# A change to a kernel

A Trainium2 kernel in Tile. Each change is traced through the code before it is run; then its result is given, and at the end why.

## The inputs

From the reference program:

~~~python
D_MODEL = 2048
BATCH = 1
SEQ = 512
DEPTH = 1
MEM_LEN = 256
MIX_W = D_MODEL
LRU_W = MIX_W // 4
LRU_BLOCKS = 4
LRU_CONV = 4
LRU_C = 8.0
ML_W = 3 * MIX_W // 8
ML_HEADS = 4
ML_DH = ML_W // ML_HEADS
ML_QKV_BLOCK = 4
ML_CONV = 4
ML_CHUNK = 128
MO_W = MIX_W - LRU_W - ML_W
MO_HEADS = 6
MO_DH = MO_W // MO_HEADS
MOBA_BLOCK = 256
MOBA_TOPK = 3
MOBA_Q_CHUNK = 16
XA_HEADS = 4
XA_DH = 128
XA_W = XA_HEADS * XA_DH
RMS_EPS = 1e-6
LN_EPS = 1e-5
NEG_INF = -1e30
SPLIT_SIZES = (LRU_W, LRU_W, ML_W, ML_W, ML_W, ML_HEADS, ML_HEADS, MO_W, MO_W, MO_W, MO_W)
IN_COLS = sum(SPLIT_SIZES)
SPLIT_POINTS = tuple(int(v) for v in np.cumsum(SPLIT_SIZES)[:-1])
N_MEM = 256
EPS = 1e-6
NEG = -1e30
POOL_WINDOWS = (2, 4, 8, 16)
POOL_GROUPS = 4
POOL_GW = D_MODEL // 8
POOL_W = POOL_GROUPS * POOL_GW
SWA_CONFIGS = ((128, 1), (512, 4), (2048, 16))
SWA_GROUPS = 3
SWA_HPG = 4
SWA_HEADS = SWA_GROUPS * SWA_HPG
HEAD_DIM = 128
SWA_QKV = SWA_HEADS * HEAD_DIM
BLK = 128
GLA_HEADS = 4
def setup_inputs(seed=0):
    out = dict(first_inputs(seed))
    for name, value in second_inputs(seed + 1).items():
        if name != "x":
            out[name + "_2"] = value
    return out
def setup_inputs(seed=0):
    import zlib
    import numpy as np
    out = dict(_drawn_inputs(seed))
    spreads = {}
    factors = {'lru_ba': 8.0,
     'lru_bx': 8.0,
     'ml_conv_b': 3.846,
     'ml_bi': 8.0,
     'ml_norm_g': 5.972,
     'xa_norm_g': 8.0,
     'mem_norm_g': 8.0,
     'g_mem_2': 8.0,
     'pool_scale_2': 21.849,
     'w_alpha_2': 4.757,
     'b_alpha_2': 8.0,
     'g_gla_2': 8.0,
     'w_br_swa_2': 3.183}
    for name, (base, spread) in spreads.items():
        noise = np.random.default_rng([zlib.crc32(name.encode()), seed]).standard_normal(out[name].shape)
        drawn = base * np.exp(spread * noise) if base else spread * noise
        out[name] = jnp.asarray(drawn.astype(out[name].dtype))
    for name, factor in factors.items():
        out[name] = (out[name] * factor).astype(out[name].dtype)
    return out
~~~

## The kernel

This version passes the check below. Parts that the changes do not touch are left out, as marked.

~~~python
from contextlib import ExitStack
import concourse.bass as bass
import concourse.tile as tile
from concourse import mybir
from concourse.masks import make_identity
from concourse._compat import with_exitstack
F32 = mybir.dt.float32
F32R = mybir.dt.float32r
I32 = mybir.dt.int32
AF = mybir.ActivationFunctionType
ALU = mybir.AluOpType
AX = mybir.AxisListType
P = 128
T = 512
D = 2048
KD = 16
BIG = 1e30
ML_H = 4
ML_DH = 192
MO_H = 6
SWA_HPG = 4
MO_SLOPES = [2.0 ** (-2.0 * (i + 1)) for i in range(4)] + [2.0 ** (-1.0), 2.0 ** (-3.0)]
SWA_SLOPES = [2.0 ** (-8.0 * (i + 1) / 12.0) for i in range(12)]
ISQ128 = 128.0 ** -0.5
PAR = {}
_n = 0
for _name, _c in [("mix_g", 16), ("lru_cw", 16), ("lru_cb", 4), ("lru_ba", 4), ("lru_bx", 4), ("lru_lam", 4),
                  ("ml_cw", 24), ("ml_cb", 6), ("ml_g", 6), ("xa_g", 16), ("mem_g", 16), ("fin_g", 16),
                  ("pre_g", 16), ("post_g", 16), ("mem2_g", 16), ("b_merge", 64), ("pool_s", 8),
                  ("b_alpha", 4), ("g_gla", 8)]:
    PAR[_name] = (_n, _c)
    _n += _c
NPAR = _n
@with_exitstack
def kernel_body(ctx: ExitStack, tc: tile.TileContext, I: dict, out: bass.AP, dbg=None):
    nc = tc.nc
    dbg = dbg or {}
    cst = ctx.enter_context(tc.tile_pool(name="cst", bufs=1))
    wp = ctx.enter_context(tc.tile_pool(name="wp", bufs=2))
    hs = ctx.enter_context(tc.tile_pool(name="hs", bufs=1))
    io = ctx.enter_context(tc.tile_pool(name="io", bufs=2))
    dr = ctx.enter_context(tc.tile_pool(name="dr", bufs=1, space=bass.MemoryType.DRAM))
    lin = ctx.enter_context(tc.tile_pool(name="lin", bufs=3, space=bass.MemoryType.PSUM))
    mx = ctx.enter_context(tc.tile_pool(name="mx", bufs=3, space=bass.MemoryType.PSUM))
    tp = ctx.enter_context(tc.tile_pool(name="tp", bufs=2, space=bass.MemoryType.PSUM))
    LD = nc.sync
    ST = nc.sync
    def mxp():
        return mx.tile([P, T], F32, tag="mx", name="mx")
    def tpp():
        return tp.tile([P, T], F32, tag="tp", name="tp")
    ident = cst.tile([P, P], F32, name="ident")
    make_identity(nc, ident)
    ones = cst.tile([P, P], F32, name="ones")
    nc.vector.memset(ones, 1.0)
    par = cst.tile([P, NPAR], F32, name="par")
    LD.dma_start(par, I["cpar"])
    def pc(name, j=0, n=1):
        o = PAR[name][0] + j
        return par[:, o:o + n]
    hpar = cst.tile([P, 96], F32, name="hpar")
    HPO = {}
    o = 0
    for name in ("lru_ba", "lru_bx", "b_merge", "pool_s", "ml_g", "g_gla"):
        n = PAR[name][1]
        HPO[name] = o
        nc.vector.tensor_scalar_mul(hpar[:, o:o + n], pc(name, 0, n), 0.5)
        o += n
    gg = cst.tile([P, KD], F32, name="gg")
    nc.vector.tensor_tensor(gg, pc("fin_g", 0, KD), pc("pre_g", 0, KD), op=ALU.mult)
    def hc(name, j):
        return hpar[:, HPO[name] + j:HPO[name] + j + 1]
    dm = cst.tile([P, T], F32, name="dm")
    nc.gpsimd.iota(dm, pattern=[[1, T]], base=-384, channel_multiplier=-1, allow_small_or_imprecise_dtypes=True)
    dw = cst.tile([P, 256], F32, name="dw")
    nc.gpsimd.tensor_copy(dw, dm[:, 256:512])
    nc.gpsimd.affine_select(dm, dm, pattern=[[-1, T]], compare_op=ALU.is_ge, fill=-BIG, base=384, channel_multiplier=1)
    nc.gpsimd.affine_select(dw, dw, pattern=[[-1, 256]], compare_op=ALU.is_ge, fill=-BIG, base=128, channel_multiplier=1)
    nc.gpsimd.affine_select(dw, dw, pattern=[[1, 256]], compare_op=ALU.is_ge, fill=-BIG, base=0, channel_multiplier=-1)
    d32 = cst.tile([P, P], F32, name="d32")
    nc.gpsimd.affine_select(d32.rearrange("p (a b) -> p a b", b=32),
                            dm[:, 384:512].rearrange("p (a b) -> p a b", b=32),
                            pattern=[[32, 4], [0, 32]], compare_op=ALU.is_ge, fill=-BIG, base=31,
                            channel_multiplier=-1)
    def reset_mask(pool, tag, parts, chunk, bufs=1):
        t = pool.tile([P, T], F32, tag=tag, name=f"r{chunk}", bufs=bufs)[:parts]
        nc.gpsimd.memset(t, 1.0)
        nc.gpsimd.memset(t.rearrange("p (a b) -> p a b", b=chunk)[:, :, 0:1], 0.0)
        return t
    def split_tiles():
        return (wp.tile([P, 1024], F32R, tag="whi", name="whi", bufs=2),
                wp.tile([P, 1024], F32R, tag="wlo", name="wlo", bufs=2))
    def split_w(src, n):
        hi, lo = split_tiles()
        split_to(hi[:, :n], lo[:, :n], src)
        return hi, lo
    def load_w(src):
        raw = wp.tile([P, 2048], F32, tag="raw", name="raw", bufs=3)
        LD.dma_start(raw[:, :src.shape[1]], src)
        return raw
    def split_to(hi, lo, src):
        nc.scalar.copy(hi, src)
        nc.vector.tensor_tensor(lo, src, hi.bitcast(F32), op=ALU.subtract)
    class Plain:
        def __init__(self, tiles, per=4):
            self.t, self.per = tiles, per
        def hi(self, kt):
            return self.t[kt // self.per][:, 0, kt % self.per]
        def lo(self, kt):
            return self.t[kt // self.per][:, 1, kt % self.per]
    def slot(i, shape, dt=F32, name="sl"):
        return hs.tile(shape, dt, tag=f"s{i}", name=f"{name}{i}")
    def plain(slots):
        return Plain([slot(i, [P, 2, 4, T], F32R, "h") if isinstance(i, int) else i for i in slots])
    def mm3(ps, whi, wlo, H, kt, first, last):
        nc.tensor.matmul(ps, whi, H.hi(kt), start=first, stop=False)
        nc.tensor.matmul(ps, whi, H.lo(kt), start=False, stop=False)
        nc.tensor.matmul(ps, wlo, H.hi(kt), start=False, stop=last)
    def linp():
        return lin.tile([P, T], F32, tag="lin", name="lin")
    def proj_T(units, nk, H, evac):
        ct = 0
        ps = None
        for u in units:
            raw = load_w(u)
            for hf in range(2):
                whi, wlo = split_w(raw[:, hf * 1024:(hf + 1) * 1024], 1024)
                for b in range(8):
                    kt = (hf * 8 + b) % nk
                    if kt == 0:
                        ps = linp()
                    s = slice(b * P, (b + 1) * P)
                    mm3(ps, whi[:, s], wlo[:, s], H, kt, kt == 0, kt == nk - 1)
                    if kt == nk - 1:
                        evac(ct, ps)
                        ct += 1
    def proj_K(units, H, k0, nk, evac):
        for ct in range(units.shape[0]):
            raw = load_w(units[ct])
            ps = linp()
            i = 0
            while i < nk:
                n = min(nk - i, (nk + 1) // 2 if nk > 8 else nk)
                whi, wlo = split_w(raw[:, i * P:(i + n) * P], n * P)
                for b in range(n):
                    s = slice(b * P, (b + 1) * P)
                    mm3(ps, whi[:, s], wlo[:, s], H, k0 + i + b, i + b == 0, i + b == nk - 1)
                i += n
            evac(ct, ps)
    SM = ("a", "b", "s2", "s1", "s4", "s3", "d")
    HSRC = {"s1": ("c", "d", ALU.add), "s2": ("s1", "a", ALU.subtract), "s3": ("a", "c", ALU.subtract),
            "s4": ("b", "s2", ALU.subtract)}
    WSRC = {"a": "11", "b": "21", "s2": "t2", "s3": "t3", "s1": "t1", "s4": "22", "d": "t4"}
    WSUM = {"t1": ("12", "11"), "t2": ("22", "t1"), "t3": ("22", "12"), "t4": ("21", "t2")}
    MDST = {"a": (("11", None), ("21", None)), "b": (("11", "11"),), "s2": (("21", "21"),), "s1": (("22", "21"),),
            "s4": (("12", "22"),), "s3": (("21", "21"), ("22", "22")), "d": (("21", "21"),)}
    class Combos:
        def __init__(self):
            self.t = {m: slot(i, [P, 2, 8, 256], F32R, "c") for i, m in enumerate(SM)}
        def fill(self, part, m):
            for v in ("s1", "s2") if m == "s2" else (m,):
                if v in HSRC and (v, m) != ("s1", "s1"):
                    x, y, op = HSRC[v]
                    for kg in range(2):
                        eng = nc.gpsimd if kg else nc.vector
                        eng.tensor_tensor(part[v][kg], part[x][kg], part[y][kg], op=op)
            for kg in range(2):
                ks = slice(4 * kg, 4 * kg + 4)
                split_to(self.t[m][:, 0, ks], self.t[m][:, 1, ks], part[m][kg])
        def put(self, k, h1, h2, buf):
            part = {"a": h1[:, :256], "c": h1[:, 256:], "b": h2[:, :256], "d": h2[:, 256:]}
            for m, (x, y, op) in HSRC.items():
                part[m] = buf()
                nc.gpsimd.tensor_tensor(part[m], part[x], part[y], op=op)
            return [(self.t[m][:, 0, k], self.t[m][:, 1, k], part[m]) for m in SM]
        @staticmethod
        def scale(xs, g, rb, kgs):
            for kg in kgs:
                for j in range(4):
                    x, gc = xs[kg][:, j], g(4 * kg + j)
                    if j % 2:
                        nc.vector.scalar_tensor_tensor(x, x, gc, rb, op0=ALU.mult, op1=ALU.mult)
                    else:
                        nc.scalar.activation(x, x, AF.Copy, scale=gc)
                        eng = nc.gpsimd if j else nc.vector
                        eng.tensor_tensor(x, x, rb, op=ALU.mult)
    def proj_S(units, C, fns, lead=None):
        for pr in range(0, len(units), 2):
            r1, r2 = load_w(units[pr]), load_w(units[pr + 1])
            part = {"11": r1[:, :1024], "21": r1[:, 1024:], "12": r2[:, :1024], "22": r2[:, 1024:]}
            ct = [ev_tile() for _ in range(2)]
            cc = {f"{t + 1}{j + 1}": fns[pr + j].half(ct[j], t) for j in range(2) for t in range(2)}
            f1, f2 = fns[pr].src, fns[pr + 1].src
            for m in SM:
                if lead:
                    lead(m)
                v = WSRC[m]
                for nm in ("t1", "t2") if m == "s2" else (v,):
                    if nm in WSUM and nm not in part:
                        x, y = WSUM[nm]
                        part[nm] = part[y] if nm == "t4" else wp.tile([P, 1024], F32, tag="ws", name="ws")
                        nc.gpsimd.tensor_tensor(part[nm], part[x], part[y], op=ALU.subtract)
                whi, wlo = split_w(part[v], 1024)
                ps = linp()[:, :256]
                h = C.t[m]
                for k in range(8):
                    s = slice(k * P, (k + 1) * P)
                    nc.tensor.matmul(ps, whi[:, s], h[:, 0, k], start=(k == 0), stop=False)
                    nc.tensor.matmul(ps, whi[:, s], h[:, 1, k], start=False, stop=False)
                    nc.tensor.matmul(ps, wlo[:, s], h[:, 0, k], start=False, stop=(k == 7))
                for o, x in MDST[m]:
                    p = f1(ps) if o in ("11", "21") else f2(ps)
                    if x is None:
                        nc.scalar.copy(cc[o], p)
                    else:
                        nc.vector.tensor_tensor(cc[o], cc[x], p, op=ALU.add)
            for j in range(2):
                fns[pr + j].finish(ct[j])
    def narrow(raw, n, C, scratch):
        def pack(src, i):
            t = scratch(i, [P, 8, 2 * n], F32R)
            split_to(t[:, :, :n], t[:, :, n:], src)
            return t
        w1, w2 = raw[:, 0:8], raw[:, 8:16]
        df = scratch(3, [P, 8, n], F32)
        nc.vector.tensor_tensor(df, w2, w1, op=ALU.subtract)
        p1, p2, p3 = pack(w1, 0), pack(w2, 1), pack(df, 2)
        ps = linp()
        for t, terms in enumerate((((p1, "a"), (p2, "b")), ((p1, "s1"), (p3, "d")))):
            i = 0
            for pk, m in terms:
                for k in range(8):
                    for q in range(2):
                        nc.tensor.matmul(ps[:2 * n, t * 256:(t + 1) * 256], pk[:, k], C.t[m][:, q, k],
                                         start=(i == 0), stop=(i == 31))
                        i += 1
        return ps[:2 * n]
    def sub(units, a, b):
        return [units[i] for i in range(a, b)]
    scr = {}
    def spill(name, src, view=None):
        d = dr.tile([src.shape[0], T], F32, tag=name, name=name)
        scr[name] = d
        ST.dma_start(d, src)
        if name in dbg:
            nc.gpsimd.dma_start(dbg[name], src)
    def ev_tile():
        return io.tile([P, T], F32, tag="ev", name="ev", bufs=4)
    flip = [0]
    def copy_any(dst, src):
        flip[0] ^= 1
        if flip[0]:
            nc.scalar.copy(dst, src)
        else:
            nc.vector.tensor_copy(dst, src)
    rr = None
    def rescale(t):
        if rr is not None:
            nc.vector.tensor_tensor(t, t, rr, op=ALU.mult)
    def rescale_perm(t, perm):
        if rr is not None:
            tv = t if perm is None else t.rearrange("p (c l) -> p c l", c=perm)
            rv = rr if perm is None else rr.rearrange("p (l c) -> p c l", c=perm)
            nc.vector.tensor_tensor(tv, tv, rv, op=ALU.mult)
    class Raw:
        def __init__(self, name, perm=None):
            self.name, self.perm = name, perm
        def half(self, t, i):
            if self.perm is None:
                return t[:, i * 256:(i + 1) * 256]
            n = 256 // self.perm
            return t.rearrange("p (c l) -> p c l", c=self.perm)[:, :, i * n:(i + 1) * n]
        def src(self, ps):
            return ps if self.perm is None else ps.rearrange("p (l c) -> p c l", c=self.perm)
        def finish(self, t):
            rescale_perm(t, self.perm)
            spill(self.name, t)
    class Silu2(Raw):
        def finish(self, t):
            rescale(t)
            th = io.tile([P, T], F32, tag="th", name="th")
            nc.scalar.activation(th, t, AF.Tanh, scale=0.5)
            nc.vector.scalar_tensor_tensor(t, th, 1.0, t, op0=ALU.add, op1=ALU.mult)
            spill(self.name, t)
    class Tanh(Raw):
        def __init__(self, name, bias):
            super().__init__(name)
            self.bias = bias
        def finish(self, t):
            rescale(t)
            nc.scalar.activation(t, t, AF.Tanh, scale=0.5, bias=self.bias)
            spill(self.name, t)
    def ld_stage(src, n=T):
        t = io.tile([P, T], F32, tag="st", name="st")
        LD.dma_start(t[:, :n], src)
        return t
    def ld_mix(src, parts=P):
        t = mp.tile([P, T], F32, tag="mst", name="mst", bufs=2)[:parts]
        LD.dma_start(t, src)
        return t
    def y_tile():
        return mp.tile([P, T], F32, tag="yo", name="yo", bufs=2)
    class Sq:
        def __init__(self, pool, n=T, tag="acc", bufs=2, eng=None):
            self.n, self.c, self.late = n, 0, None
            self.eng = [eng] if eng else [nc.vector, nc.gpsimd]
            self.a = [pool.tile([P, T], F32, tag=tag, name="acc", bufs=bufs)[:, :n] for _ in self.eng]
        def flush(self):
            if self.late:
                k, q = self.late
                self.eng[k].tensor_tensor(self.a[k], self.a[k], q, op=ALU.add)
                self.late = None
        def add(self, src, scale=1.0, eng=None, late=False):
            self.flush()
            k = self.c % len(self.eng)
            if self.c < len(self.eng):
                nc.scalar.activation(self.a[k], src, AF.Square, scale=scale)
            else:
                q = io.tile([P, T], F32, tag="th", name="sq")[:, :self.n]
                if eng:
                    eng.tensor_tensor(q, src, src, op=ALU.mult)
                else:
                    nc.scalar.activation(q, src, AF.Square, scale=scale)
                self.late = k, q
                if not late:
                    self.flush()
            self.c += 1
        def mean_sq(self, dst_ps, col):
            self.flush()
            m = len(self.a)
            for i in range(self.n // P):
                for k in range(m):
                    nc.tensor.matmul(dst_ps[:, col + i:col + i + 1], self.a[k][:, i * P:(i + 1) * P], ones[:, 0:1],
                                     start=(k == 0), stop=(k == m - 1))
    def rsqrt(r, x, t, n, scale, bias):
        nc.vector.tensor_scalar(t, x, scale, bias, op0=ALU.mult, op1=ALU.add)
        nc.scalar.activation(r, t, AF.Sqrt)
        nc.vector.reciprocal(r, r)
        nc.vector.scalar_tensor_tensor(t, t, -0.5, r, op0=ALU.mult, op1=ALU.mult)
        nc.vector.tensor_tensor(t, t, r, op=ALU.mult)
        nc.vector.scalar_tensor_tensor(r, t, 1.5, r, op0=ALU.add, op1=ALU.mult)
    def rstd_of(ms_ps, col, nt):
        r = io.tile([P, 8], F32, tag="rst", name="rst", bufs=4)
        rsqrt(r[:, 4:4 + nt], ms_ps[:, col:col + nt], r[:, :nt], nt, 1.0 / D, 1e-6)
        return r[:, 4:4 + nt]
    def bcast_cols(cols, nt, pool, tag, bufs=1):
        pb = mxp()
        for i in range(nt):
            dg = io.tile([P, P], F32, tag="dg", name="dg", bufs=2)
            nc.vector.tensor_scalar_mul(dg, ident, cols[:, i:i + 1])
            nc.tensor.matmul(pb[:, i * P:(i + 1) * P], ones, dg, start=True, stop=True)
        rb = pool.tile([P, nt * P], F32, tag=tag, name="rb", bufs=bufs)
        nc.scalar.copy(rb, pb[:, :nt * P])
        return rb
    def load_H(H, names):
        for kt, nm in enumerate(names):
            s = ld_stage(scr[nm])
            split_to(H.hi(kt), H.lo(kt), s)
    class MemKV:
        def __init__(self, src, g, wk_units, wv_units, pre):
            self.src, self.g, self.units, self.pre = src, g, (wk_units, wv_units), pre
            self.d = [dr.tile([P, 1024], F32, tag=f"{pre}{k}", name=f"{pre}{k}") for k in range(2)]
        def unit(self, kind, u, pv, buf):
            if kind == 0 and u == 0:
                self.sq = Sq(io, 256, "ev", 4)
            mraw = load_w(self.src[:, 4 * u:4 * u + 4].rearrange("p a b -> p (a b)"))
            raw = load_w(self.units[kind][u])
            for hf in range(2):
                ab = []
                for b in range(2):
                    x = mraw[:, (2 * hf + b) * 256:(2 * hf + b + 1) * 256]
                    gc = pc(self.g, 4 * u + 2 * hf + b)
                    t = buf(2 * hf + b, F32R).rearrange("p (a b) -> p a b", a=2)
                    mhi, mlo = t[:, 0], t[:, 1]
                    ab.append((mhi, mlo))
                    nc.scalar.activation(mhi, x, AF.Copy, scale=gc)
                    nc.vector.scalar_tensor_tensor(mlo, x, gc, mhi.bitcast(F32), op0=ALU.mult, op1=ALU.subtract)
                    if kind == 0:
                        self.sq.add(x)
                whi, wlo = split_w(raw[:, hf * 1024:(hf + 1) * 1024], 1024)
                for b, (mhi, mlo) in enumerate(ab):
                    kt = 4 * u + 2 * hf + b
                    s = slice(b * T, (b + 1) * T)
                    for r in range(2):
                        rs = slice(r * P, (r + 1) * P)
                        nc.tensor.matmul(pv[r], mhi[:, rs], whi[:, s], start=(kt == 0), stop=False)
                        nc.tensor.matmul(pv[r], mhi[:, rs], wlo[:, s], start=False, stop=False)
                        nc.tensor.matmul(pv[r], mlo[:, rs], whi[:, s], start=False, stop=(kt == KD - 1))
        def finish(self, kind, pv):
            if kind == 0:
                ms = tpp()
                self.sq.mean_sq(ms, 0)
                self.rs = cst.tile([P, 2], F32, tag="mrs", name="mrs")
                nc.vector.tensor_copy(self.rs, rstd_of(ms, 0, 2))
            d = self.d[kind]
            for r in range(2):
                t = io.tile([P, T], F32, tag="th", name="kvt")
                nc.scalar.activation(t, pv[r], AF.Copy, scale=self.rs[:, r:r + 1])
                if kind == 0:
                    pt = tpp()
                    for h in range(4):
                        nc.tensor.transpose(pt[:, h * P:(h + 1) * P], t[:, h * P:(h + 1) * P], ident)
                    nc.scalar.copy(t, pt)
                    ST.dma_start(d.rearrange("p (h b) -> p h b", h=4)[:, :, r * P:(r + 1) * P], t.rearrange("p (h b) -> p h b", h=4))
                else:
                    ST.dma_start(d[:, r * T:(r + 1) * T], t)
        def part(self, kind, buf, ps=linp):
            pv = [ps() for _ in range(2)]
            for u in range(4):
                self.unit(kind, u, pv, buf)
            self.finish(kind, pv)
    def ld_kv(pool, kv):
        kT = pool.tile([P, 4, 256], F32, tag="x4a", name="akT")
        LD.dma_start(kT.rearrange("p a b -> p (a b)"), kv[0])
        vN = [ld_stage(kv[1][:, r * T:(r + 1) * T]) for r in range(2)]
        return kT, vN
    S0 = ExitStack()
    kp_ = S0.enter_context(tc.tile_pool(name="kp0", bufs=1))
    xs = [kp_.tile([P, 4, T], F32, name=f"xc{i}") for i in range(2)]
    xl = slot(6, [P, 8, T], name="xl")
    xs += [xl[:, 0:4], xl[:, 4:8]]
    cs = slot(5, [P, 4, 4, 256], name="cs")
    halves = lambda c, t: [xs[c + i][:, :, t * 256:(t + 1) * 256] for i in range(2)]
    part = {"a": halves(0, 0), "c": halves(0, 1), "b": halves(2, 0), "d": halves(2, 1), "s1": [cs[:, 0], cs[:, 1]],
            "s2": [cs[:, 2], cs[:, 3]], "s3": halves(0, 0), "s4": [cs[:, 2], cs[:, 3]]}
    sq = Sq(io, T, "ev", 4)
    for i in range(8):
        j = 2 * (i % 2)
        LD.dma_start(xs[i // 2][:, j:j + 2], I["xT"][:, 2 * i:2 * i + 2])
        for k in range(2):
            sq.add(xs[i // 2][:, j + k], eng=nc.vector if i % 2 and k else None)
    ms = tpp()
    sq.mean_sq(ms, 0)
    rb = bcast_cols(rstd_of(ms, 0, 4), 4, io, "ev", 4)
    C = Combos()
    def lead(m):
        if m in ("a", "b"):
            C.scale(xs, lambda kt: pc("mix_g", kt), rb, (0, 1) if m == "a" else (2, 3))
        if m == "d":
            for i in range(2):
                dc = xs[i][:, :, 256:]
                (nc.gpsimd.tensor_copy if i else nc.scalar.copy)(dc, part["d"][i])
            part["d"] = halves(0, 1)
        C.fill(part, m)
    mkv = MemKV(I["memT"], "mem_g", I["xa_wk"], I["xa_wv"], "xkv")
    mkv.part(0, lambda i, dt: kp_.tile([P, T], dt, tag="kv", name="kv"))
    wl1 = I["w_in"]
    proj_S(sub(wl1, 0, 2), C, [Raw("mo_q0"), Raw("mo_k0")], lead)
    S0.close()
    PA = ExitStack()
    mp = PA.enter_context(tc.tile_pool(name="mp", bufs=1))
    def log1p_exp_neg_abs(u, a, z):
        nc.vector.scalar_tensor_tensor(a, z, -1.0, z, op0=ALU.mult, op1=ALU.max)
        nc.scalar.activation(a, a, AF.Exp, scale=-1.0)
        nc.vector.tensor_scalar_add(u, a, 1.0)
        nc.vector.scalar_tensor_tensor(a, u, -1.0, a, op0=ALU.add, op1=ALU.subtract)
        nc.scalar.activation(u, u, AF.Ln)
        nc.vector.tensor_tensor(u, u, a, op=ALU.subtract)
    XW = T + 3
    def mtile(tag, shape=None, name=None, bufs=1):
        return mp.tile(shape or [P, XW], F32, tag=tag, name=name or tag, bufs=bufs)
    def mlstm_gates():
        row = lambda tag: mtile(tag)[0:4, :T]
        ig, z, lf, b, e, tmp = (row(t) for t in ("oq", "ok", "ovN", "opT", "osc0", "osc1"))
        M = cst.tile([P, T], F32, tag="rr", name="mM")[0:4]
        gb = mp.tile([4, 2], F32, name="gb")
        LD.dma_start(gb, I["ml_b"])
        for j, (t, o) in enumerate(((ig, 0), (z, 4))):
            lo = ld_mix(scr["ml_if"][8 + o:12 + o], 4)
            LD.dma_start(t, scr["ml_if"][o:o + 4])
            nc.vector.scalar_tensor_tensor(t, t, gb[:, j:j + 1], lo, op0=ALU.add, op1=ALU.add)
        log1p_exp_neg_abs(lf, tmp, z)
        nc.vector.scalar_tensor_tensor(lf, z, 0.0, lf, op0=ALU.min, op1=ALU.subtract)
        r128 = reset_mask(mp, "mst", 4, P, 2)
        nc.vector.tensor_tensor_scan(b, r128, lf, 0.0, op0=ALU.mult, op1=ALU.add)
        nc.vector.tensor_tensor(e, ig, b, op=ALU.subtract)
        sint, wt = lf, z
        mprev = mp.tile([4, 8], F32, name="mprev")
        nc.vector.memset(mprev[:, 0:1], 0.0)
        for c in range(4):
            s = slice(c * P, (c + 1) * P)
            nc.vector.tensor_tensor_scan(M[:, s], e[:, s], e[:, s], mprev[:, c:c + 1], op0=ALU.max, op1=ALU.max)
            nc.scalar.activation(sint[:, s], M[:, s], AF.Exp, scale=-1.0, bias=mprev[:, c:c + 1])
            if c < 3:
                last = slice(c * P + P - 1, c * P + P)
                nc.vector.tensor_tensor(mprev[:, c + 1:c + 2], M[:, last], b[:, last], op=ALU.add)
                nc.vector.tensor_scalar_mul(mprev[:, 4 + c:5 + c], M[:, last], -1.0)
                nc.scalar.activation(wt[:, s], e[:, s], AF.Exp, bias=mprev[:, 4 + c:5 + c])
        emm = ig
        nc.vector.tensor_tensor(emm, b, M, op=ALU.add)
        nc.scalar.activation(emm, emm, AF.Exp, scale=-1.0)
        ct = tpp()
        for c in range(4):
            s = slice(c * P, (c + 1) * P)
            for q, src in enumerate((e, sint, emm, wt)):
                if q == 3 and c == 3:
                    continue
                nc.tensor.transpose(ct[:, (c * 4 + q) * 4:(c * 4 + q) * 4 + 4], src[:, s], ident[0:4, 0:4])
        col = mp.tile([P, 4, 4, 4], F32, name="mcol")
        colf = col.rearrange("p c q h -> p (c q h)")
        nc.vector.tensor_copy(colf[:, 0:60], ct[:, 0:60])
        wk = mp.tile([P, 3, 4], F32, name="mwk")
        nc.vector.tensor_scalar_mul(wk, col[:, 0:3, 3, :], float(ML_DH) ** -0.5)
        so = tpp()
        sd = mp.tile([4, 3, 4], F32, name="msd")
        for c in range(3):
            nc.vector.tensor_scalar_mul(sd[:, c], ident[0:4, 0:4], sint[:, c * P + P - 1:c * P + P])
            nc.tensor.matmul(so[:, c * 4:c * 4 + 4], ones[0:4], sd[:, c], start=True, stop=True)
        sold = mp.tile([P, 3, 4], F32, name="msold")
        nc.vector.tensor_copy(sold.rearrange("p c h -> p (c h)"), so[:, 0:12])
        return dict(col=col, wk=wk, sold=sold, M=M)
    def to_N(src, dst):
        pt = tpp()
        for c in range(4):
            nc.tensor.transpose(pt[:, c * P:(c + 1) * P], src[:, c * P:(c + 1) * P], ident)
        nc.scalar.copy(dst, pt)
        return dst.rearrange("p (a b) -> p a b", a=4)
    def moba_head(h):
        qT, kT = mtile("oq")[:, :T], mtile("ok")[:, :T]
        LD.dma_start(qT, scr[f"mo_q{h}"])
        LD.dma_start(kT, scr[f"mo_k{h}"])
        vN = to_N(ld_mix(scr[f"mo_v{h}"]), mtile("ovN")[:, :T])
        po = mxp()
        for i in range(4):
            n = (i + 1) * P
            sp = mxp()
            nc.tensor.matmul(sp[:, :n], qT[:, i * P:(i + 1) * P], kT[:, :n], start=True, stop=True)
            sc = mtile(f"osc{i % 2}")
            nc.vector.scalar_tensor_tensor(sc[:, :n], dm[:, 384 - i * P:T], MO_SLOPES[h] / ISQ128, sp[:, :n], op0=ALU.mult, op1=ALU.add)
            m = mp.tile([P, 4], F32, tag="om", name="om", bufs=2)
            nc.vector.reduce_max(m[:, 0:1], sc[:, :n], axis=AX.X)
            nc.vector.tensor_scalar_mul(m[:, 1:2], m[:, 0:1], -ISQ128)
            nc.scalar.activation(sc[:, :n], sc[:, :n], AF.Exp, scale=ISQ128, bias=m[:, 1:2], accum_out=m[:, 2:3])
            nc.vector.reciprocal(m[:, 3:4], m[:, 2:3])
            nc.vector.tensor_scalar_mul(sc[:, :n], sc[:, :n], m[:, 3:4])
            pt = tpp()
            for j in range(i + 1):
                nc.tensor.transpose(pt[:, j * P:(j + 1) * P], sc[:, j * P:(j + 1) * P], ident)
            pT = mtile("opT")
            nc.scalar.copy(pT[:, :n], pt[:, :n])
            for j in range(i + 1):
                nc.tensor.matmul(po[:, i * P:(i + 1) * P], vN[:, j], pT[:, j * P:(j + 1) * P], start=(j == 0), stop=(j == i))
        z = ld_mix(scr[f"mo_z{h}"])
        y = y_tile()
        nc.vector.scalar_tensor_tensor(y, po, 0.5, z, op0=ALU.mult, op1=ALU.mult)
        spill(f"y_mo{h}", y)
    for h in range(MO_H):
        f = [Raw(f"mo_q{h}"), Raw(f"mo_k{h}"), Raw(f"mo_v{h}"), Silu2(f"mo_z{h}")]
        i = 0 if h else 2
        proj_S(sub(wl1, 4 * h + i, 4 * h + 4), C, f[i:])
        if h:
            moba_head(h - 1)
        else:
            graw = mtile("ok", [P, KD, 8])
            LD.dma_start(graw, I["w_if"])
            gps = narrow(graw, 8, C, lambda i, sh, dt: mp.tile(sh, dt, tag=("osc0", "osc1", "opT", "ovN", "oq")[i], name="nw"))
            gsb = y_tile()[:16]
            nc.vector.tensor_copy(gsb, gps)
            spill("ml_if", gsb)
            G = mlstm_gates()
    proj_S(sub(wl1, 24, 32), C, [Raw(f"lru_x{j}") for j in range(4)] + [Silu2(f"lru_z{j}") for j in range(4)])
    moba_head(MO_H - 1)
    lc = mp.tile([P, 3, 4], F32, name="lc")
    nc.vector.tensor_scalar_mul(lc[:, 0], pc("lru_lam", 0, 4), -1.0)
    log1p_exp_neg_abs(lc[:, 1], lc[:, 2], lc[:, 0])
    nc.vector.scalar_tensor_tensor(lc[:, 1], lc[:, 0], 0.0, lc[:, 1], op0=ALU.max, op1=ALU.add)
    nc.vector.tensor_scalar_mul(lc[:, 0], lc[:, 1], -4.0)
    nc.vector.tensor_scalar_mul(lc[:, 1], lc[:, 1], 4.0)
    def lru_tile(g):
        wa, wx = mtile("bdm", [P, P]), mtile("cmask", [P, P])
        LD.dma_start(wa, I["lru_w"][:, 0, g])
        LD.dma_start(wx, I["lru_w"][:, 1, g])
        xt = mtile("oq")
        nc.vector.memset(xt[:, 0:3], 0.0)
        LD.dma_start(xt[:, 3:XW], scr[f"lru_x{g}"])
        xc, tr, ti, a, a2 = (mtile(t)[:, :T] for t in ("ok", "ovN", "opT", "osc0", "osc1"))
        cw = PAR["lru_cw"][0] + 4 * g
        nc.scalar.activation(xc, xt[:, 3:XW], AF.Identity, scale=par[:, cw + 3:cw + 4], bias=pc("lru_cb", g))
        for r in range(3):
            nc.vector.scalar_tensor_tensor(xc, xt[:, r:r + T], par[:, cw + r:cw + r + 1], xc, op0=ALU.mult, op1=ALU.add)
        pr = mxp()
        nc.tensor.matmul(pr, wa, xc, start=True, stop=True)
        pi = mxp()
        nc.tensor.matmul(pi, wx, xc, start=True, stop=True)
        nc.scalar.activation(tr, pr, AF.Tanh, scale=0.5, bias=hc("lru_ba", g))
        nc.scalar.activation(ti, pi, AF.Tanh, scale=0.5, bias=hc("lru_bx", g))
        nc.scalar.activation(a, tr, AF.Exp, scale=lc[:, 0, g:g + 1], bias=lc[:, 0, g:g + 1])
        nc.scalar.activation(tr, tr, AF.Tanh, scale=lc[:, 1, g:g + 1], bias=lc[:, 1, g:g + 1])
        nc.scalar.activation(a2, a, AF.Square)
        nc.vector.scalar_tensor_tensor(a2, a2, 1.0, tr, op0=ALU.add, op1=ALU.mult)
        r = xt[:, :T]
        nc.vector.tensor_scalar_max(a2, a2, 1e-36)
        nc.scalar.activation(r, a2, AF.Ln)
        nc.scalar.activation(r, r, AF.Exp, scale=-0.5)
        nc.scalar.activation(tr, r, AF.Square)
        nc.gpsimd.tensor_tensor(r, r, a2, op=ALU.mult)
        nc.vector.tensor_tensor(tr, tr, a2, op=ALU.mult)
        nc.vector.tensor_scalar(tr, tr, -1.0, 3.0, op0=ALU.mult, op1=ALU.add)
        nc.vector.tensor_tensor(a2, r, tr, op=ALU.mult)
        nc.vector.scalar_tensor_tensor(ti, ti, 1.0, xc, op0=ALU.add, op1=ALU.mult)
        nc.vector.tensor_tensor(ti, ti, a2, op=ALU.mult)
        nc.vector.tensor_tensor_scan(xc, a, ti, 0.0, op0=ALU.mult, op1=ALU.add)
        z = ld_mix(scr[f"lru_z{g}"])
# ... lines 604 to 610 left out
    bdm = mtile("bdm", [P, P])
# ... lines 612 to 617 left out
    bw = mp.tile([P, 3, 6, 4], F32, name="bw")
    LD.dma_start(bw, I["ml_qkv"])
    cmask = mtile("cmask", [P, P])
    nc.gpsimd.memset(cmask, 0.0)
    nc.gpsimd.affine_select(cmask, cmask, pattern=[[1, P]], compare_op=ALU.is_ge, fill=BIG, base=0, channel_multiplier=-1)
    def mlstm_pair(p, G):
        col, wk, sold, M = G["col"], G["wk"], G["sold"], G["M"]
        X = slot(4, [P, 4096], name="mX")
        Y = slot(5, [P, 4096], name="mY")
        Z = slot(6, [P, 4096], name="mZ")
# ... lines 628 to 647 left out
        for j in range(3):
# ... lines 649 to 668 left out
            if j < 2:
                nc.scalar.copy(vN[:, :, j, 0:128], pv)
            else:
                for hh in range(2):
                    nc.scalar.copy(vN[:, :, hh, 128:192], pv[:, :, hh * 64:(hh + 1) * 64])
            kp = tpp()
            for c in range(3):
# ... lines 676 to 691 left out
        for hh in range(2):
# ... lines 693 to 695 left out
            sel = mp.tile([4, P], F32, tag="msel", name="msel")
# ... lines 697 to 758 left out
    H = plain([0, 1, 2, 3])
    def take(names, k0):
        for i, nm in enumerate(names):
            t = ld_stage(scr[nm])
            split_to(H.hi(k0 + i), H.lo(k0 + i), t)
    take([f"y_lru{j}" for j in range(4)] + [f"y_mo{j}" for j in range(6)], 0)
    def ev_x1a(ct, ps):
        s = ld_stage(I["xT"][:, ct])
        t = ev_tile()
        nc.vector.tensor_tensor(t, ps, s, op=ALU.add)
        spill(f"x1a_{ct}", t)
    proj_K(I["w_out_a"], H, 0, 10, ev_x1a)
    mkv.part(1, lambda i, dt: mp.tile([P, T], dt, tag=("oq", "ok", "ovN", "opT")[i], name="kv"))
# ... lines 772 to 774 left out
    PB = ExitStack()
    xp = PB.enter_context(tc.tile_pool(name="xp", bufs=1))
    HX = plain([0, 1, 4, 5])
    sq = Sq(xp)
    def ev_x1(ct, ps):
        s = ld_stage(scr[f"x1a_{ct}"])
        t = ev_tile()
        nc.vector.tensor_tensor(t, ps, s, op=ALU.add)
        sq.add(t)
        g = pc("xa_g", ct)
        nc.scalar.activation(HX.hi(ct), t, AF.Copy, scale=g)
        nc.vector.scalar_tensor_tensor(HX.lo(ct), t, g, HX.hi(ct).bitcast(F32), op0=ALU.mult, op1=ALU.subtract)
        spill(f"x1_{ct}", t)
# ... lines 788 to 790 left out
    rx = cst.tile([P, 4], F32, name="rx")
# ... lines 792 to 801 left out
    HO = plain([xp.tile([P, 2, 4, T], F32R, name="ho")])
    def att_mem_head(q, kT, vN, h, pT, e, done):
        po = mxp()
        for i2 in range(2):
# ... lines 806 to 810 left out
            m = io.tile([P, 4, 2], F32, tag="am", name="am")
# ... lines 812 to 835 left out
    for kind in range(2):
        mkv.part(kind, lambda i, dt: mv2[:, i])
    nkv = mkv.d
    s1 = Sq(xp, T, "acc", 2, nc.vector)
    s2 = Sq(xp, T, "acc", 2, nc.gpsimd)
    C = Combos()
    pair, jobs = [None], []
    sums, nsum = wp.tile([P, 2048], F32, tag="raw", name="hsum", bufs=3), [0]
    def sum_buf():
        nsum[0] = (nsum[0] + 1) % 8
        return sums[:, nsum[0] * 256:(nsum[0] + 1) * 256]
    def ev_x2(i, ps):
        ct = i // 2 + 8 * (i % 2)
        s1.flush()
        s2.flush()
        s = ld_stage(scr[f"x1_{ct}"])
        t = ev_tile()
        nc.vector.tensor_tensor(t, ps, s, op=ALU.add)
        s1.add(t, late=True)
        s2.add(t, scale=pc("fin_g", ct), late=True)
        spill(f"x2_{ct}", t)
        if i % 2 == 0:
            pair[0] = wp.tile([P, 1024], F32, tag="ws", name="hn")
# ... lines 859 to 868 left out
    ms = tpp()
    s1.mean_sq(ms, 0)
    s2.mean_sq(ms, 4)
    r1 = rstd_of(ms, 0, 4)
    m2 = io.tile([P, 8], F32, tag="rst", name="rst2", bufs=4)
# ... lines 874 to 876 left out
    r12 = io.tile([P, 8], F32, tag="rst", name="r12", bufs=4)
# ... lines 878 to 884 left out
    PE_ = ExitStack()
    mp = PE_.enter_context(tc.tile_pool(name="mp2", bufs=1))
    wl2 = I["w_in_2"]
    u0 = 0
    def seg_proj(fns):
        nonlocal u0
        proj_S(sub(wl2, u0, u0 + len(fns)), C, fns)
        u0 += len(fns)
    def m2t(name="m2"):
        return mp.tile([P, T], F32, tag="m2", name=name, bufs=4)
    rcw = mp.tile([P, 16], F32, name="rcw")
    nc.gpsimd.iota(rcw, pattern=[[1, 16]], base=1, channel_multiplier=0, allow_small_or_imprecise_dtypes=True)
    nc.vector.reciprocal(rcw, rcw)
    def pool_group(g):
        w = 2 << g
        wpl = mp.tile([P, 2, 256], F32, tag="x4b", name="pw")
        LD.dma_start(wpl, I["w_pool"][:, g])
        pl = mp.tile([P, 2, T], F32, tag="x4a", name="pp")
# ... lines 903 to 923 left out
    lraw = mp.tile([P, KD, 16], F32, tag="x4a", name="lraw")
    LD.dma_start(lraw, I["w_lr"])
    lps = narrow(lraw, 16, C, lambda i, sh, dt: mp.tile(sh, dt, tag="m2", name="nw", bufs=4))
# ... lines 927 to 934 left out
    def mem_done(h, po):
        z = ld_mix(scr[f"mz{h}"])
        y = y_tile()
        nc.vector.scalar_tensor_tensor(y, po, 0.5, z, op0=ALU.mult, op1=ALU.mult)
        spill(f"y_m{h}", y)
# ... lines 940 to 944 left out
    PERM = {0: None, 1: 4, 2: 16}
# ... lines 946 to 960 left out
    def unperm(g, ap):
        return ap if g == 0 else ap.rearrange("p (l c) -> p c l", c=PERM[g])
    def asperm(g, ap):
        return ap if g == 0 else ap.rearrange("p (c l) -> p c l", c=PERM[g])
    ss = mp.tile([P, 3, 3, 4, 4], F32, name="ss")
    swt = [slot(i, [P, 4096], name="sw") for i in range(2)]
    def p_slice(hh, g, b):
        t = swt[hh // 2][:, 2048 * (hh % 2):]
        if g == 0:
            o = 0 if b == 0 else 128 + 256 * (b - 1)
            return t[:, o:o + (128 if b == 0 else 256)]
        o = 896 + 512 * (g - 1) + 128 * b
        return t[:, o:o + 128]
    def swa_scores(hh):
        for g in range(3):
# ... lines 976 to 998 left out
            nm = io.tile([P, 8], F32, tag="rst", name="wnm", bufs=4)[:, 0:4]
# ... lines 1000 to 1005 left out
    def swa_merge():
# ... lines 1007 to 1009 left out
        la = mp.tile([4, 2, T], F32, tag="x4a", name="wla")
# ... lines 1011 to 1035 left out
    def swa_out(hh):
        acc = m2t("wacc")
        for g in range(3):
            vN = to_N(ld_mix(scr[f"sv{g}{hh}"]), m2t("wvN"))
            po = mxp()
            for b in range(4):
# ... lines 1042 to 1047 left out
                pT = mp.tile([P, 256], F32, tag="x4b" if b % 2 else "x4a", name="wpT")
# ... lines 1049 to 1073 left out
    wl_ = mp.tile([32, 2, T], F32, tag="x4a", name="wal")
# ... lines 1075 to 1077 left out
    def gla_head(h):
        A = slot(0, [P, 8, T], name="gA")
        B = slot(1, [P, 8, T], name="gB")
# ... lines 1081 to 1107 left out
        for b in range(4):
            n = P if b < 3 else 64
            nc.tensor.transpose(kp[:n, b * P:(b + 1) * P], k[:, b * P:b * P + n], ident)
        nc.scalar.copy(kN[:, 0:384], kp[:, 0:384])
        nc.scalar.copy(kN[0:64, 384:512], kp[0:64, 384:512])
        for j in range(2):
            v = ld_mix(scr[f"cv{2 * h + j}"])
# ... lines 1115 to 1124 left out
        S = {0: None}
# ... lines 1126 to 1170 left out
        def ev_branch(ct, ps, i=i, gi=gi):
            g = ld_stage(scr[f"g{gi}_{ct}"])
            if i == 0:
                nc.vector.scalar_tensor_tensor(mg(ct), g, 1.0, ps, op0=ALU.add, op1=ALU.mult)
            else:
                t = ev_tile()
                nc.vector.scalar_tensor_tensor(t, g, 1.0, ps, op0=ALU.add, op1=ALU.mult)
                nc.gpsimd.tensor_tensor(mg(ct), mg(ct), t, op=ALU.add)
        proj_T(sub(I[w], 0, nk), nk, yh, ev_branch)
    FP = ExitStack()
    fp = FP.enter_context(tc.tile_pool(name="fp", bufs=1))
    H = plain([4, 0, 5, 6])
# ... lines 1183 to 1187 left out
    oft = [slot(1, [P, 8, T], name="of"), fp.tile([P, 8, T], F32, name="of2")]
    of = lambda kt: oft[kt // 8][:, kt % 8]
    sq = Sq(fp, T, "acc", 1, nc.vector)
    def ev_o(ct, ps):
        sq.add(ps)
        nc.vector.tensor_scalar_mul(of(ct), ps, pc("post_g", ct))
        t = xmt[ct // 8][:, ct % 8]
        LD.dma_start(t, scr[f"x2_{ct}"])
        nc.vector.scalar_tensor_tensor(t, t, pc("fin_g", ct), rb1, op0=ALU.mult, op1=ALU.mult)
# ... lines 1197 to 1200 left out
    for kt in range(KD):
        eng = nc.gpsimd if kt % 3 == 2 else nc.vector
        o = of(kt)
        eng.tensor_tensor(o, o, rb, op=ALU.mult)
        eng.tensor_tensor(o, o, xmt[kt // 8][:, kt % 8], op=ALU.add)
        LD.dma_start(out[kt * P:(kt + 1) * P, :], o)
    FP.close()
def _layout(inputs):
# ... lines 1209 to 1211 left out
    def blocks(m):
        k, c = m.shape
        nk = k // 128
        cpu = 16 // nk
        u = c // (128 * cpu)
        return np.ascontiguousarray(m.reshape(nk, 128, u, cpu, 128).transpose(2, 1, 3, 0, 4)).reshape(u, 128, 2048)
    def rows_n(m):
        return np.ascontiguousarray(m.reshape(4, 4, 128, 512).transpose(0, 2, 1, 3)).reshape(4, 128, 2048)
    def actT(x):
        n = x.shape[0]
        return np.ascontiguousarray(x.T.reshape(16, 128, n).transpose(1, 0, 2))
    def mlp(off=0):
        s = []
        for p in range(2):
            for h in (2 * p, 2 * p + 1):
                s.append(slice(off + h * 192, off + h * 192 + 128))
            for h in (2 * p, 2 * p + 1):
                s.append(slice(off + h * 192 + 128, off + h * 192 + 192))
        return s
    def ml_order(v):
        return np.concatenate([v[..., s] for s in mlp()], axis=-1)
    o = {}
    o["xT"], o["memT"], o["mem2T"] = actT(a["x"][0]), actT(a["mem"][0]), actT(a["mem_2"][0])
    W = w["w_in"]
# ... lines 1236 to 1244 left out
    tiles = lambda m: np.ascontiguousarray(
        m.reshape(-1, 128, 16, 128).transpose(2, 1, 0, 3)).reshape(16, 128, -1)
# ... lines 1247 to 1251 left out
    W = w["w_in_2"]
# ... lines 1253 to 1294 left out
def kernel(**inputs):
    import numpy as np
    import concourse.bacc as bacc
    from concourse.bass_utils import run_bass_kernel_spmd
    arrays = {f"in_{k}": v for k, v in _layout(inputs).items()}
    nc = bacc.Bacc("TRN2", target_bir_lowering=False, num_devices=1)
    I = {k[3:]: nc.dram_tensor(k, v.shape, mybir.dt.from_np(v.dtype), kind="ExternalInput").ap() for k, v in arrays.items()}
    out = nc.dram_tensor("out_0_dram", (D, T), F32, kind="ExternalOutput").ap()
    with tile.TileContext(nc) as tc:
        kernel_body(tc, I, out)
    r = run_bass_kernel_spmd(nc, [arrays], core_ids=[0])
    return np.ascontiguousarray(np.asarray(r.results[0]["out_0_dram"]).T)[None]
~~~

## The check

Each version is built for the chip and then run in the instruction-level simulator with its race detector on. The run must end, and the outputs must be finite and agree with the reference within bounds. A version can fail by a data race, a semaphore race, a deadlock, NaN or inf, wrong values, a read of memory that it has not written, or a refusal by the build. The simulator fills memory that was never written with NaN and refuses most reads of bytes that still belong to an earlier tile. Tile gives a tile its slot at its first write; tiles of one tag take their slots in the order in which the code first writes them, while other ready work may be reordered; a deadlock over slots is found when the kernel is built.

## Change 1, to the kernel above

~~~diff
--- before.py
+++ after.py
@@ -147,7 +147,7 @@
                     mm3(ps, whi[:, s], wlo[:, s], H, k0 + i + b, i + b == 0, i + b == nk - 1)
                 i += n
             evac(ct, ps)
-    SM = ("a", "b", "s2", "s1", "s4", "s3", "d")
+    SM = ("a", "b", "s2", "s1", "d", "s4", "s3")
     HSRC = {"s1": ("c", "d", ALU.add), "s2": ("s1", "a", ALU.subtract), "s3": ("a", "c", ALU.subtract),
             "s4": ("b", "s2", ALU.subtract)}
     WSRC = {"a": "11", "b": "21", "s2": "t2", "s3": "t3", "s1": "t1", "s4": "22", "d": "t4"}
@@ -436,11 +436,6 @@
     def lead(m):
         if m in ("a", "b"):
             C.scale(xs, lambda kt: pc("mix_g", kt), rb, (0, 1) if m == "a" else (2, 3))
-        if m == "d":
-            for i in range(2):
-                dc = xs[i][:, :, 256:]
-                (nc.gpsimd.tensor_copy if i else nc.scalar.copy)(dc, part["d"][i])
-            part["d"] = halves(0, 1)
         C.fill(part, m)
     mkv = MemKV(I["memT"], "mem_g", I["xa_wk"], I["xa_wv"], "xkv")
     mkv.part(0, lambda i, dt: kp_.tile([P, T], dt, tag="kv", name="kv"))
~~~

### Trace

1. The diff, hunk by hunk.
 - Hunk 1: `SM` goes from a, b, s2, s1, s4, s3, d to a, b, s2, s1, d, s4, s3. It is read in `Combos.__init__` (index i picks pool tag `s{i}`), in `Combos.put`, and in `proj_S` (order of the seven products).
 - Hunk 2: `lead` loses the copy of `part["d"]` into the upper halves of `xs[0]` and `xs[1]`, and the rebinding of `part["d"]` to `halves(0, 1)`.

2. Order of the output sums. `MDST` now runs a, b, s2, s1, d, s4, s3. "21" is set by a, raised by s2, copied into "22" by s1 as `cc["21"] + p`, and only then raised by d. s4 makes "12" from "22", which d does not touch. s3 comes last and adds to "21" and "22". Moving d ahead of s4 and s3 alters neither "12" nor "22", so the algebra holds.

3. Weight side. For d, `WSRC` gives t4, and `part[nm] = part[y]` puts "21" − t2 on t2's tile. Does a later step need t2 or the old "21"? s4 reads "22"; s3 reads t3 = "22" − "12". Neither does. Tag `ws` still sees t1, t2, t3 over two bufs, and t1's last read (s1's split) still precedes t3's first write. This closes.

4. Activation side of the first `proj_S`. `part["s3"] = halves(0, 0)` overwrites a in place, and c is `halves(0, 1)`. The removed copy used to overwrite c after s3; now c stays whole until s3 reads it. d is read from `halves(2, 1)`, in `xs[2]` and `xs[3]`, which are views of `xl`. It was scaled at `m == "b"` with kgs (2, 3), and s1 read it before. The values are right.

5. Slot map under the new `SM`: a s0, b s1, s2 s2, s1 s3, d s4, s4 s5, s3 s6. Before: s4 on tag s4, s3 on s5, d on s6. Pool `hs` has `bufs=1`, so each tag holds one tile. Two tags already hold source tiles: `xl = slot(6, [P, 8, T])` and `cs = slot(5, [P, 4, 4, 256])`. Each is 16384 bytes per partition, the same as a Combos tile of [P, 2, 8, 256].

6. Is d on tag s4 safe without the copy? The copy was needed when d's own tile sat on tag s6, on top of `xl`, its source. Tag s4 has no earlier tile in the printed lines up to here, so `split_to` reads `xl` and writes a free slot. The removal is sound for d.

7. s3 on tag s6, `xl` being the earlier tile. `fill(part, "s3")` computes a − c within `xs[0]`/`xs[1]`, which are pool `kp0` tiles, and splits from there. `xl`'s last reads are d's split and s4's subtraction (`part["b"]` = `halves(2, 0)`), both written earlier in the code. By itself this slot would be released before s3's first write.

8. s4 on tag s5, `cs` being the earlier tile. Trip m = "s4": for kg 0 and 1, `part["s4"][kg]` = b − s2 is written to `cs[:, 2]` and `cs[:, 3]`. Then `split_to(self.t[m][:, 0, ks], self.t[m][:, 1, ks], part[m][kg])` runs. At kg = 0, `nc.scalar.copy(hi, src)` has src = `cs[:, 2]` and hi in `C.t["s4"]`, whose first write this is. That write needs the tag s5 slot, still owned by `cs`.

9. Can `cs` be released before that copy? A release waits for every accessor of the tile. The accessors of `cs` include this very copy, the subtract behind it (`nc.vector.tensor_tensor(lo, src, ...)`), and the kg = 1 split of `cs[:, 3]`. The copy waits for the slot, the slot waits for `cs`'s release, and the release waits for the copy. There is one buffer and no second copy of s4's data outside `cs`; `lead` now copies nothing out. The cycle is closed.

10. Did the earlier order have the same cycle? There tag s5 went to s3, whose source is `xs[0]`/`xs[1]`; s4, the last user of `cs`, wrote tag s4. No tile sat on its own source except d, and the copy took care of that. So the cycle is new.

11. The second `Combos()` goes through `put`, partly in `ev_x2`, whose lines are left out; the verdict does not rest on it.

12. Forecast: the arithmetic, the weights and d's direct read all close. The s4 split needs the slot of the tile that it reads, on every schedule, at the first `proj_S`. The slot wait can never end, so the build should stop on a slot deadlock before any value is computed.

Verdict before the run: it deadlocks (chance of passing: 3 in 100).

### Result

The version deadlocked.

~~~text
DeadlockException: Deadlock detected!
Tile c5_210 (needed by I-700, InstTensorCopy from kernel.py::102) is waiting for a slot of tag 's5' of pool 'hs' (bufs=1); all of that tag's slots are held by cs5_119.
Tile mX4_7231 (needed by I-7235, InstMemset from kernel.py::640) is waiting for a slot of tag 's4' of pool 'hs' (bufs=1); all of that tag's slots are held by c4_209.
Tile mZ6_7233 (needed by I-7234, InstMemset from kernel.py::639) is waiting for a slot of tag 's6' of pool 'hs' (bufs=1); all of that tag's slots are held by c6_211.
Tile msel_7435 (needed by I-7436, InstTensorCopy from kernel.py::692) is waiting for a slot of tag 'msel' (without tag= or offset=, a tile's tag is its name) of pool 'mp' (bufs=1); all of that tag's slots are held by msel_7355.
Tile bdm_5012 (needed by I-5014, InstDMACopy from kernel.py::566) is waiting for a slot of tag 'bdm' (without tag= or offset=, a tile's tag is its name) of pool 'mp' (bufs=1); all of that tag's slots are held by bdm_4969.
Tile cmask_5013 (needed by I-5015, InstDMACopy from kernel.py::567) is waiting for a slot of tag 'cmask' (without tag= or offset=, a tile's tag is its name) of pool 'mp' (bufs=1); all of that tag's slots are held by cmask_4970.
Tile whi_785 (needed by I-787, InstTensorCopy from kernel.py::102) is waiting for a slot of tag 'whi' (without tag= or offset=, a tile's tag is its name) of pool 'wp' (bufs=2); all of that tag's slots are held by whi_702, whi_740.
Tile raw_1175 (needed by I-1176, InstDMACopy from kernel.py::99) is waiting for a slot of tag 'raw' (without tag= or offset=, a tile's tag is its name) of pool 'wp' (bufs=3); all of that tag's slots are held by raw_1173, raw_779, raw_781.
Tile ws_971 (needed by I-972, InstTensorTensor from kernel.py::202) is waiting for a slot of tag 'ws' (without tag= or offset=, a tile's tag is its name) of pool 'wp' (bufs=2); all of that tag's slots are held by ws_846, ws_848.
[cut]
~~~

## Trying a fix

Steps 8 and 9 found it: `c5_210`, s4's product tile, needs tag `s5` at I-700, line 102, while `cs5_119`, its source, holds the only slot. The message is cut. A repair must give s4 another tag: exchange those of s4 and s3.

~~~diff
--- before.py
+++ after.py
@@ -157,5 +157,5 @@
     class Combos:
         def __init__(self):
-            self.t = {m: slot(i, [P, 2, 8, 256], F32R, "c") for i, m in enumerate(SM)}
+            self.t = {m: slot(i, [P, 2, 8, 256], F32R, "c") for i, m in enumerate(SM[:5] + ("s3", "s4"))}
         def fill(self, part, m):
             for v in ("s1", "s2") if m == "s2" else (m,):
~~~

s4 now lands on `s6`: both subtractions that read b from `xl` precede its first split, and d was split before. s3 lands on `s5` after the s4 splits, the last reads of `cs`, and reads only `xs[0]` and `xs[1]`. Tile sizes and the product order stay. The remaining risk is the left-out code around the second `Combos`, where the job order changed; its buffers likely still suffice. Chance of passing: 90 in 100.

The patched version passed the check.

The check passed, so the patch cures the fault for the check: the s5 cycle is gone and the outputs agree with the reference. The patched version was not run on a chip. The cause's "must give s4 another tag" is too strong: copying s4's data out of `cs` before the split would also open the cycle. The new `SM` stays whole. The forecast's "likely still suffice" guessed at left-out lines; the second `Combos` passed with the rest.

## Why change 1 failed

The deciding rule comes from Tile's rules and the message: a `bufs=1` tag has one slot, and the slot is released only after all accessors of its tile.

Before the change s4 sat on tag s4, while s3, read from `xs[0]`/`xs[1]`, took s5. Only d sat on its own source, and the removed copy moved that source data off.

On a chip. The build stops while the instructions are being ordered, so no program exists and nothing reaches a chip.

The trace in hindsight. Steps 8 and 9 decided it, and the message and the patched version bear them out. Step 7's reasoning about the readers of `xl` serves the patched version too, in which s4 takes s6 once its subtractions are done. Step 11 set aside the left-out lines of `ev_x2`, and nothing rested on them. The value claims of steps 2 to 4 could not be run in the failing version; the patched version keeps that product order and passes.

To carry over. When a change reorders a list whose index picks a `bufs=1` tag, check for each tile whether its first write reads the earlier tile of that same tag, or whether any other access of that earlier tile has to wait for that write.
